# A change to a kernel

A Trainium2 kernel in raw Bass. Each change is traced through the code before it is run; then its result is given, and at the end why.

## The inputs

From the reference program:

~~~python
D_MODEL = 2048
BATCH = 1
SEQ = 256
DEPTH = 1
GDN_HEADS = 8
GDN_HEAD_DIM = 128
GDN_WIDTH = GDN_HEADS * GDN_HEAD_DIM
GDN_CONV = 4
GDN_CHUNK = 64
MOBA_HEADS = 8
MOBA_HEAD_DIM = 128
MOBA_WIDTH = MOBA_HEADS * MOBA_HEAD_DIM
MOBA_BLOCK = 256
MOBA_TOPK = 3
MOBA_Q_CHUNK = 16
REL_BUCKETS = 32
REL_MAX_DIST = 2048
D_FF = ((8 * D_MODEL // 3 + 255) // 256) * 256
PROJ_SPLITS = (GDN_WIDTH,) * 4 + (GDN_HEADS,) * 2 + (MOBA_WIDTH,) * 3 + (D_MODEL,) * 2
D_PROJ = sum(PROJ_SPLITS)
RMS_EPS = 1e-6
NEG_INF = -1e30
DEPTH_2 = 2
N_A = DEPTH_2 // 2
N_B = DEPTH_2 - N_A
A_QK_DIM = 128
A_V_DIM = 2 * A_QK_DIM
A_HEADS = D_MODEL // A_V_DIM
A_WIDTH = A_HEADS * A_V_DIM
B_HEAD_DIM = 128
B_HEADS = D_MODEL // B_HEAD_DIM
B_WIDTH = B_HEADS * B_HEAD_DIM
BLOCK = 128
NEG = -1e30
EPS = 1e-5
DN_ALPHA = (2.0 * DEPTH_2) ** 0.25
DN_BETA = (8.0 * DEPTH_2) ** -0.25
_drawn_inputs = setup_inputs
def setup_inputs(seed=0):
    out = dict(first_inputs(seed))
    for name, value in second_inputs(seed + 1).items():
        if name != "x":
            out[name + "_2"] = value
    return out
def setup_inputs(seed=0):
    import zlib
    import numpy as np
    out = dict(_drawn_inputs(seed))
    spreads = {}
    factors = {'q_norm_w': 4.722,
     'k_norm_w': 4.987,
     'b_mod_2': 5.634,
     'a_lam_q2_2': 2.698,
     'a_lam_k2_2': 8.0,
     'a_subln_g_2': 8.0,
     'kv_b_mod_2': 8.0}
    for name, (base, spread) in spreads.items():
        noise = np.random.default_rng([zlib.crc32(name.encode()), seed]).standard_normal(out[name].shape)
        drawn = base * np.exp(spread * noise) if base else spread * noise
        out[name] = __import__('jax').numpy.asarray(drawn.astype(out[name].dtype))
    for name, factor in factors.items():
        out[name] = (out[name] * factor).astype(out[name].dtype)
    return out
~~~

## The kernel

This version passes the check below. Parts that the changes do not touch are left out, as marked.

~~~python
import math
from contextlib import ExitStack
import numpy as np
import concourse.bass as bass
from concourse import mybir
F32 = mybir.dt.float32
F32R = mybir.dt.float32r
ALU = mybir.AluOpType
ACT = mybir.ActivationFunctionType
AX = mybir.AxisListType
ds = bass.ds
P = 128
T = 256
HALVES = T // P
D = 2048
KD = D // P
H1 = 8
DH = 128
# ... lines 19 to 24 left out
COLS = 512
RING = 4
RMS_EPS = 1e-6
EPS = 1e-5
NEG = -1e30
# ... lines 30 to 33 left out
BUCKETS, MAX_DIST = 32, 2048
IDENT, ONES, CAUSAL, DIST = 0, 128, 256, 384
KEEP_W = 640
FLIP, INCL, LEVELS, RESET, ONEHOT = 0, 128, 256, 1024, 1280
EARLY_W = 1792
LEVEL_SIZES = [1, 2, 4, 8, 16, 32]
MIX_W, FFN_W, CONV_W = 0, 16, 32
QN_W, KN_W, C_VEC, B_MOD = 128, 129, 130, 146
# ... lines 42 to 44 left out
def shape_constants():
# ... lines 46 to 53 left out
    early = np.zeros((P, EARLY_W), np.float32)
# ... lines 55 to 68 left out
class Chain:
    def __init__(self, engine, sem):
        self.engine, self.sem, self.n = engine, sem, 0
    def inc(self, ins):
        ins.then_inc(self.sem, 1)
        self.n = self.n + 1
    def wait(self):
        self.engine.wait_ge(self.sem, self.n)
    def link(self, ins):
        self.inc(ins)
        self.wait()
def block_kernel(nc, x, norm_mix_w, w_in, conv_w, a_log, dt_bias, gdn_o_norm_w, q_norm_w, k_norm_w,
# ... lines 81 to 85 left out
    with ctx:
        at = [16512]
        def place(name, shape, dtype, offset=None):
            nbytes = 4 * int(np.prod(shape[1:]))
            if offset is None:
                offset = at[0]
# ... lines 92 to 100 left out
        small = place("small", [P, 512], F32)
# ... lines 102 to 107 left out
        def slot(name, n, shape, dtype=F32, extra=0):
            return place(name, shape, dtype, region + n * K8 + extra)
        conv_out = slot("conv_out", 0, [P, 3 * H1, T])
# ... lines 111 to 117 left out
        early = slot("early", 14, [P, EARLY_W], extra=0)
# ... lines 119 to 121 left out
        sq = slot("sq", 7, [P, 4, 512])
# ... lines 123 to 132 left out
        gates8 = slot("gates8", 12, [P, 5, T])
        g_rows32 = slot("g_rows32", 12, [P, T], extra=5 * T * 4)
        onorm_bc = slot("onorm_bc", 12, [P, DH], extra=6 * T * 4)
        v_new = half_slot("v_new", 0, [P, HALVES, HG, DH])
# ... lines 137 to 139 left out
        u_gdn = half_slot("u_gdn", 7, [P, HALVES, HG, DH])
        w_t = [slot(f"w_t{g}", 1, [P, HG, T], extra=g * K8 // 2) for g in range(2)]
        inv = [slot(f"inv{g}", 2, [P, HALVES, HG, P], extra=g * K8 // 2) for g in range(2)]
        o_gdn = slot("o_gdn", 13, [P, HALVES, H1, DH])
        z_sb = half_slot("z_sb", 3, [P, HALVES, W1])
        o_sq = slot("o_sq", 7, [P, H1, DH])
# ... lines 146 to 152 stand in the diff
        probs = slot("probs", 11, [P, 4, 3 * P], extra=2048)
        probs_t = slot("probs_t", 12, [P, 2, 3 * P])
        yb_hi = slot("yb_hi", 4, [P, H1, T], F32R)
        yb_lo = slot("yb_lo", 7, [P, H1, T], F32R)
        gates = slot("gates", 0, [P, HALVES, 2 * D])
# ... lines 158 to 160 left out
        hid_lo = slot("hid_lo", 0, [P, KF, T], F32R, extra=KF * T * 4)
# ... lines 162 to 186 left out
        SS, RR, GCOL, BB, EGL, NEGA, ALOG, DTB = 0, 32, 64, 128, 144, 176, 177, 178
        E6, E5, QNS, BFC, MX, SUM, RCP, LAM, RELB, FCOL, CACT = (
            179, 180, 181, 182, 192, 256, 320, 384, 400, 416, 448)
        c_act = small[:, CACT:CACT + KD]
        def sm(col, n=1, p0=0, p1=P):
            return small[p0:p1, col:col + n]
        def over_free(ap, n):
            return ap.unsqueeze(2).broadcast_to([ap.shape[0], ap.shape[1], n])
        def over_heads(ap, n):
            return ap.unsqueeze(1).broadcast_to([ap.shape[0], n, ap.shape[1]])
        ident = keep[:, IDENT:IDENT + P]
        ones = keep[:, ONES:ONES + P]
        bank = [ctx.enter_context(nc.psum_tensor(f"bank{b}", [P, COLS], F32)) for b in range(8)]
        acc = (bank[0:2], bank[2:4])
        TURN, SPARE, MODB = 4, 6, 7
        spill = nc.dram_tensor("spill", (T, 8 * W1), F32).ap()
        gate_scr = nc.dram_tensor("gate_scr", (32, T), F32).ap()
        rel_scr = nc.dram_tensor("rel_scr", (H1, 512), F32).ap()
        f_scr = nc.dram_tensor("f_scr", (H3, T), F32).ap()
        mods = nc.dram_tensor("mods", (MOD_COLS // P, P), F32).ap()
        SPILL_Z, SPILL_QKV, SPILL_GATES = 0, W1, 4 * W1
# ... lines 208 to 226 left out
        def halves(ap2d):
            return ap2d.rearrange("(h p) c -> p h c", p=P)
# ... lines 229 to 232 left out
        drained = (sem("drainedA"), sem("drainedB"))
        turned, turn_hi, turn_free = sem("turned"), sem("turn_hi"), sem("turn_free")
# ... lines 235 to 238 left out
        S = {}
        def signal(name):
            if name not in S:
                S[name] = sem(name)
            return S[name]
# ... lines 244 to 255 left out
        products, unit0, body0, turn0, mod0, cut0 = {}, 0, 0, 0, 0, 0
        for name, bodies, units, turns in PLAN:
# ... lines 258 to 276 left out
        def rest(slots):
            for _ in range(slots):
                yield
# ... lines 280 to 282 left out
        def _(sp):
            loads = signal("vectors_in")
            sp.dma_start(keep[:], keep_const).then_inc(signal("keep_in"), 16)
            sp.dma_start(xs[:], halves(x[0])).then_inc(signal("x_in"), 16)
            for dst, src in vector_rows():
                sp.dma_start(dst, src).then_inc(loads, 16)
            sp.dma_start(early[:], early_const).then_inc(signal("early_in"), 16)
            sp.dma_start(ws_raw[:], w_in[0][:, 4 * W1:4 * W1 + 2 * H1].rearrange("(t p) n -> p t n", p=P)).then_inc(
                signal("ws_in"), 16)
            def load(pr, i, j, w, pair, col):
                if not (isinstance(i, int) and pr.unit0 + i * pr.units + j < RING):
                    sp.wait_ge(lo_done, i * pr.units + (pr.unit0 + j - RING + 1))
                src = w[2 * P * pair:2 * P * (pair + 1), ds(col, COLS)].rearrange("(t p) n -> p t n", p=P)
                sp.dma_start(raw[:, j % RING], src).then_inc(w_landed[j % RING], 16)
# ... lines 297 to 374 left out
        def _(pe):
            def turn(n, src):
                if not isinstance(n, int) or n >= 2:
                    pe.wait_ge(turn_free, n - 1)
# ... lines 379 to 383 left out
            def turn_all(n0, pairs, block_of):
                for q in range(pairs):
                    def src(f, th, q=q):
# ... lines 387 to 389 left out
            def turn_stage(pr, i, x):
                pe.wait_ge(drained[x], i * 2 + 2 * (pr.body0 + 1))
                first = pr.turn0 + (2 * x if pr.turns == 4 else 0)
                for q in range(2):
                    def src(f, th, q=q):
# ... lines 395 to 415 left out
            def mod_reduce(n):
                pe.wait_ge(gemv_step, n * KD + KD)
                pe.matmul(bank[MODB][0:1, :], ones[:, 0:1], gemv_sum[:], start=True, stop=True).then_inc(mod_sum, 1)
# ... lines 419 to 453 left out
            pe.wait_ge(turn_free, 8)
# ... lines 455 to 463 left out
            pr = products["qkv"]
            turned_body("qkv", 0, u_hi, u_lo)
            with pe.Fori(1, pr.bodies) as i:
                turned_body("qkv", i, u_hi, u_lo)
            def four_heads(dst, lhs, rhs, th):
                for h in range(HG):
# ... lines 470 to 495 stand in the diff
                        pe.wait_ge(signal("kv_turn_used"), 4 * hg + g - 1)
                    for h in range(HG):
                        b = conv_out[:, (1 + g // 2) * H1 + HG * hg + h, th * P:(th + 1) * P]
                        ins = pe.transpose(bank[4 + g % 2][:, h * P:(h + 1) * P], b, ident)
                    ins.then_inc(signal("kv_turned"), 1)
                    yield
                yield
                def kq(b, first, th):
                    tok = slice(th * P, (th + 1) * P)
                    for h in range(HG):
                        ins = pe.matmul(bank[b][:, h * P:(h + 1) * P], conv_out[:, H1 + HG * hg + h, tok],
                                        conv_out[:, first + HG * hg + h, tok], start=True, stop=True)
                    return ins
                pe.wait_ge(signal("kv_turn_used"), 4 * hg + 4)
                kq(4, H1, 0)
                kq(5, 0, 0).then_inc(signal("kq"), 1)
# ... lines 512 to 518 stand in the diff
                kq(4, 0, 1).then_inc(signal("kq"), 1)
                yield from rest(3)
                pe.wait_ge(signal("inv_first"), 2 * hg + 2)
                pe.wait_ge(signal("kq_used"), 4 * hg + 4)
                for th in range(HALVES):
                    for h in range(HG):
                        ins = pe.transpose(bank[5 + th][:, h * P:(h + 1) * P], inv_t[:, th, h], ident)
                    ins.then_inc(signal("inv_turned"), 1)
                yield from rest(2)
# ... lines 528 to 562 left out
                for n in range(T // CHUNK):
# ... lines 564 to 583 left out
                    if n == 2:
                        pe.wait_ge(signal("o_copied"), 2 * hg + 1)
# ... lines 586 to 592 left out
                    ins.then_inc(signal("o_sum"), 1)
# ... lines 594 to 596 left out
            for i in range(pr.bodies):
                def due(j, i=i):
                    if i == 0 and j == 3:
                        turn_stage(products["qkv"], products["qkv"].bodies - 1, 1)
                    next(mixer, None)
                plain_body("spill", i, u_hi, u_lo, due)
            for _ in mixer:
                pass
            pe.wait_ge(signal("o_copied"), 4)
            pe.wait_ge(signal("ya_ready"), HALVES)
            pr = products["branch"]
            turn_all(pr.ahead0, H1 // 2, lambda f, th: o_gdn[:, th, f])
# ... lines 609 to 616 stand in the diff
            pe.wait_ge(signal("bias_in"), 16)
            flip = early[:, FLIP:FLIP + P]
            def moba_scores(h):
                if h >= 2:
                    pe.wait_ge(signal("b_exp"), h - 1)
                b = bank[h % 2]
                for o, q, keys, bias in ((b[:, 0:P], 0, P, bias_b[:, h, P:T]), (b[:, P:3 * P], 1, T, bias_b[:, h])):
                    pe.matmul(o, qk_t[:, h, q * P:(q + 1) * P], qk_t[:, H1 + h, 0:keys], start=True, stop=False)
                    ins = pe.matmul(o, flip, bias, start=False, stop=True)
# ... lines 626 to 635 left out
            for h in range(H1):
# ... lines 637 to 644 left out
                pe.matmul(b[:, P:T], qkv_b[:, 1, 2 * H1 + h], pt[:, T:3 * P], start=False, stop=True).then_inc(
# ... lines 646 to 660 left out
            pe.wait_ge(turn_free, pr.turn0 + pr.bodies * pr.turns)
# ... lines 662 to 665 left out
            pe.wait_ge(turn_free, pr.turn0)
# ... lines 667 to 677 left out
            pe.wait_ge(turn_free, pr.turn0 + pr.bodies * pr.turns)
            plain("down", hid_hi, hid_lo)
            def modulated(name, n):
                pr = products[name]
                if n < 2:
                    pe.wait_ge(signal("mod_rows_in"), 16 * (n + 1))
                    r0, r1 = ((0, 48), (48, 128))[n]
                    pe.transpose(bank[SPARE][:, 0:r1 - r0], mod_rows[0:r1 - r0, :], ident[0:r1 - r0, 0:r1 - r0]).then_inc(
# ... lines 686 to 692 left out
                pe.wait_ge(turn_free, pr.turn0)
# ... lines 694 to 721 left out
            def gate_product(name, p, queries, width, parts):
                pr = products[name]
                for i in range(pr.bodies):
                    def due(j, i=i):
# ... lines 726 to 731 left out
                        for h in heads_at(p, slot, 4):
                            if h == 0:
                                pe.wait_ge(turn_free, pr.ahead0)
# ... lines 735 to 739 left out
            def second_out(name, block_of, n):
# ... lines 741 to 744 left out
                pe.wait_ge(turn_free, pr.turn0)
                plain(name, s_hi, s_lo)
            modulated("v2", 0)
            pe.matmul(bank[SPARE][:, 128:130], ones, small[:, LAM:LAM + 2], start=True, stop=True).then_inc(
# ... lines 749 to 781 left out
        def _(act):
            own = Chain(act, act_own)
            def split(pr, i, j):
                n0 = pr.unit0 + RING + j
                s = j % RING
                act.wait_ge(w_landed[s], i * (4 * pr.units) + 16 * (n0 // RING + 1))
                act.wait_ge(w_used, i * pr.units + (n0 - RING + 1))
# ... lines 789 to 829 left out
            def root(n, src, dst, scale, eps_col, what):
                act.activation(dst, src, ACT.Sqrt, bias=sm(eps_col, 1), scale=scale).then_inc(signal(what), 1)
# ... lines 832 to 834 left out
            own.wait()
# ... lines 836 to 847 left out
            def silu_conv(i, q):
                pr = products["qkv"]
                act.wait_ge(turn_free, i * 4 + (pr.turn0 + q + 1))
                blk = conv_out[:, ds(i * H1 + 2 * q, 2)]
                act.activation(blk, blk, ACT.Silu).then_inc(signal("silu_done"), 1)
# ... lines 853 to 867 left out
            def spill_drain(pr, i, x):
# ... lines 869 to 872 left out
                func = ACT.Silu if first < SPILL_QKV else ACT.Copy if first < SPILL_GATES else ACT.Sigmoid
# ... lines 874 to 876 left out
                act.dma_start(halves(spill[:, first:first + COLS]), stage[:, x]).then_inc(out_sem, 16)
            hd = slice(32, 32 + H1)
            four = "p (h c) -> p h c"
            def delta_net():
                act.wait_ge(signal("logits"), 1)
# ... lines 882 to 924 stand in the diff
                rows_of = slice(HG * hg, HG * hg + HG)
                act.dma_start(g_rows[:], bc_rows(gate_scr[H1:2 * H1][rows_of], HG)).then_inc(signal("g_in"), 16)
                act.dma_start(beta_rows[:], bc_rows(gate_scr[0:H1][rows_of], HG)).then_inc(signal("beta_in"), 16)
            def delta_group(hg):
                act.wait_ge(signal("g_in"), 16 * (hg + 1))
                if hg:
                    act.wait_ge(signal("q_decayed"), hg)
                    act.wait_ge(signal("o_sum"), 4 * hg)
                act.activation(exp_g[:], g_rows[:], ACT.Exp)
                act.activation(small[:, EGL + 16 * hg:EGL + 16 * hg + 16].rearrange("p (h n) -> p h n", h=HG),
                               g_rows[:, :, CHUNK - 1:T:CHUNK], ACT.Exp).then_inc(signal("exp_g"), 1)
                yield
                for th in range(HALVES):
                    act.wait_ge(signal("decay_arg"), 2 * hg + th + 1)
                    act.activation(decay[:, th], decay[:, th], ACT.Exp).then_inc(signal("decay_exp"), 1)
# ... lines 940 to 960 left out
                else:
                    act.wait_ge(signal("u_sum"), 4)
                    act.wait_ge(signal("spilledA"), 16)
                    act.wait_ge(signal("spilledB"), 16)
                    act.dma_start(z_sb[:], halves(spill[:, SPILL_Z:SPILL_Z + W1])).then_inc(signal("z_in"), 16)
                    act.dma_start(onorm_bc[:], bc_vector(gdn_o_norm_w[0])).then_inc(signal("onorm_in"), 16)
                yield from rest(6)
                for th in range(HALVES):
                    act.wait_ge(signal("o_sum"), 4 * hg + 2 * th + 2)
                    act.copy(o_gdn[:, th, HG * hg:HG * hg + HG], bank[6][:].rearrange(four, h=HG)).then_inc(
                        signal("o_copied"), 1)
                    yield from rest(6 if th == 0 else 1)
            pr = products["spill"]
            mixer = delta_net()
            for i in range(pr.bodies):
                def between(j, i=i):
                    if i == 0:
                        silu_before(j, products["qkv"].bodies - 1)
                    next(mixer, None)
                body("spill", i, spill_drain, between)
            for _ in mixer:
                pass
# ... lines 983 to 1008 stand in the diff
                               ACT.Copy, scale=sm(QNS) if q < H1 // 2 else cols[:, KN_W:KN_W + 1]).then_inc(turn_free, 1)
            def exps(p, a, src, dst):
                act.wait_ge(signal(p + "_max"), a + 1)
                c = 2 * a
                act.activation(dst[:, 0:P], src[:, 0:P], ACT.Exp, bias=sm(MX + c), accum_out=sm(SUM + c))
                act.activation(dst[:, P:3 * P], src[:, P:3 * P], ACT.Exp, bias=sm(MX + c + 1),
                               accum_out=sm(SUM + c + 1)).then_inc(signal(p + "_exp"), 1)
# ... lines 1016 to 1020 left out
            def yb_high(h):
                act.wait_ge(signal("b_out"), h + 1)
                act.copy(yb_hi[:, h], bank[TURN + h % 2][:, 0:T]).then_inc(signal("yb_high"), 1)
            for h in range(H1):
                exps("b", h, bank[h % 2], probs[:, h % 4])
                if h >= 1:
                    copy_turned("b", h - 1, probs_t)
                if h >= 2:
                    yb_high(h - 2)
            copy_turned("b", H1 - 1, probs_t)
# ... lines 1031 to 1036 stand in the diff
                    his_of_stage(products["branch"], i, 0, mix_hi)
            body("branch", 0, nothing)
            with act.Fori(1, pr.bodies) as i:
                body("branch", i, nothing, lambda j: mixed_high(j, i - 1))
            mixed_high(2, pr.bodies - 1)
            with act.Fori(0, products["w_out"].bodies) as i:
# ... lines 1043 to 1046 left out
            for th in range(HALVES):
                own.inc(act.activation(xn2[:, th], xs[:, th], ACT.Square, accum_out=sm(SS + th)))
            own.wait()
# ... lines 1050 to 1075 left out
            def out_of_turn(pr, i, q, dst, scale):
                act.wait_ge(turned, i * 4 + (pr.turn0 + q + 1))
                act.activation(dst[:, ds(i * 8 + 2 * q, 2)], bank[TURN + q % 2][:].rearrange("p (f t) -> p f t", f=2),
                               ACT.Copy, scale=scale).then_inc(turn_free, 1)
# ... lines 1080 to 1126 left out
            def gate_product(name, p, queries, width, parts):
                pr = products[name]
                for i in range(pr.bodies):
                    def between(j, i=i):
# ... lines 1131 to 1139 left out
                        for h in heads_at(p, slot, 7):
# ... lines 1141 to 1146 left out
                            if p == "d":
                                own.wait()
# ... lines 1149 to 1152 left out
            act.activation(sm(LAM, 2), bank[SPARE][:, 128:130], ACT.Exp).then_inc(signal("lam_exp"), 1)
# ... lines 1154 to 1170 left out
            act.activation(zf_sb[0:H3, 0], zf_sb[0:H3, 0], ACT.Ln, bias=1.0).then_inc(signal("forget_log"), 1)
# ... lines 1172 to 1183 left out
        def _(dve):
# ... lines 1185 to 1202 left out
            def lo_of_turn(n, parity, dst, hi, scale_col=None):
# ... lines 1204 to 1213 left out
                ins.then_inc(turn_free, 1)
            def los_of_stage(pr, i, x, dst, hi):
                for q in range(2):
                    at_ = ds(i * 4 + 2 * q, 2)
                    lo_of_turn(i * pr.turns + (pr.cut0 + q), q, dst[:, at_], hi[:, at_])
            def normed_rows(n, dst, src):
                dve.wait_ge(signal("root_x"), n)
                own.link(dve.reciprocal(sm(RR, HALVES), sm(RR, HALVES)))
                for th in range(HALVES):
                    dve.tensor_scalar(dst[:, th], src[:, th], sm(RR + th), None, ALU.mult).then_inc(signal("xn_ready"), 1)
# ... lines 1224 to 1248 left out
            def conv_pair(pr, i, q):
# ... lines 1250 to 1252 left out
                for tap in range(TAPS - 1, -1, -1):
                    s = TAPS - 1 - tap
                    for f in range(2):
                        src = b[:, f * T:(f + 1) * T]
# ... lines 1257 to 1265 left out
                ins.then_inc(turn_free, 1)
# ... lines 1267 to 1284 left out
            hd = slice(32, 32 + H1)
            four = "p (h c) -> p h c"
            def delta_net():
                logits = bank[SPARE][hd, 0:T]
                dve.wait_ge(signal("logits"), 1)
                dve.tensor_scalar(gates8[hd, 0], logits, sm(DTB, 1, 32, 40), 0.0, ALU.add, ALU.min).then_inc(
                    signal("logits_read"), 1)
                dve.tensor_scalar(gates8[hd, 1], logits, sm(DTB, 1, 32, 40), 0.0, ALU.add, ALU.max).then_inc(
                    signal("logits_read"), 1)
                dve.wait_ge(signal("logits_read"), 2)
                dve.tensor_tensor(gates8[hd, 0], gates8[hd, 0], gates8[hd, 1], ALU.subtract).then_inc(signal("softplus_arg"), 1)
                yield from rest(2)
                dve.wait_ge(signal("softplus_log"), 1)
                own.link(dve.tensor_tensor(gates8[hd, 1], gates8[hd, 1], gates8[hd, 0], ALU.add))
                own.link(dve.tensor_scalar(gates8[hd, 1], gates8[hd, 1], sm(NEGA, 1, 32, 40), -1.0, ALU.mult, ALU.mult))
                dve.wait_ge(signal("early_in"), 16)
                own.link(dve.tensor_tensor_scan(gates8[hd, 2], early[hd, RESET:RESET + T], gates8[hd, 1], 0.0, ALU.mult, ALU.add))
                by_chunk = gates8[hd, 2].rearrange("h (n c) -> h n c", c=CHUNK)
# ... lines 1303 to 1339 stand in the diff
            def delta_group(hg):
                own.wait()
                dve.wait_ge(signal("g_in"), 16 * (hg + 1))
                if hg:
                    dve.wait_ge(signal("o_sum"), 4 * hg)
                for th in range(HALVES):
                    own.link(dve.tensor_tensor(decay[:, th], g_rows[:, :, th * P:(th + 1) * P],
                                               over_free(per_token(th, 1, hg), P), ALU.subtract))
# ... lines 1348 to 1366 left out
                for th in range(HALVES):
                    yield
                    own.wait()
# ... lines 1370 to 1382 left out
                for th in range(HALVES):
                    own.link(level(0, th))
                    dve.tensor_tensor(inv_t[:, th], over_heads(ident, HG), l_level[:, th], ALU.subtract).then_inc(
# ... lines 1386 to 1432 left out
                for n in range(1, T // CHUNK):
# ... lines 1434 to 1439 left out
                    if n < T // CHUNK - 1:
                        end = small[:, EGL + 16 * hg:EGL + 16 * hg + 16].rearrange("p (h n) -> p h n", h=HG)[:, :, n:n + 1]
                        if n >= 2:
                            dve.wait_ge(signal("o_sum"), 4 * hg + n)
# ... lines 1444 to 1446 left out
                        dve.tensor_tensor(state[:, new], state[:, new], bank[5][:].rearrange(four, h=HG), ALU.add).then_inc(
# ... lines 1448 to 1454 left out
            for i in range(products["spill"].bodies):
                def between(j, i=i):
                    if i == 0:
                        conv_before(j, products["qkv"].bodies - 1)
                    next(mixer, None)
                body("spill", i, nothing, between)
            for _ in mixer:
                pass
# ... lines 1463 to 1480 stand in the diff
                own.link(dve.tensor_reduce(sm(c + 1), src[:, P:3 * P], AX.X, ALU.max))
                dve.tensor_scalar(sm(c, 2), sm(c, 2), -1.0, None, ALU.mult).then_inc(signal(p + "_max"), 1)
            def over_sums(p, a, dst):
                c = 2 * a
                dve.wait_ge(signal(p + "_exp"), a + 1)
                own.link(dve.reciprocal(sm(RCP + c, 2), sm(SUM + c, 2)))
                dve.tensor_scalar(dst[:, 0:P], dst[:, 0:P], sm(RCP + c), None, ALU.mult)
                return dve.tensor_scalar(dst[:, P:3 * P], dst[:, P:3 * P], sm(RCP + c + 1), None, ALU.mult)
            def yb_low(h):
                dve.wait_ge(signal("yb_high"), h + 1)
                dve.tensor_tensor(yb_lo[:, h], bank[TURN + h % 2][:, 0:T], yb_hi[:, h].bitcast(F32), ALU.subtract).then_inc(
# ... lines 1492 to 1503 left out
            def branch_drain(pr, i, x):
# ... lines 1505 to 1507 left out
                if x == 1:
                    dve.wait_ge(drained[1], i * 2 + 2 * (pr.body0 + 1))
                    for th in range(HALVES):
                        dve.tensor_tensor(stage[:, 0, th], stage[:, 0, th], stage[:, 1, th], ALU.add).then_inc(
# ... lines 1512 to 1515 left out
            body("branch", 0, branch_drain)
            with dve.Fori(1, pr.bodies) as i:
                body("branch", i, branch_drain, lambda j: mixed_low(j, i - 1))
            mixed_low(2, pr.bodies - 1)
            def add_to_x(pr, i, x):
                for th in range(HALVES):
                    c = xs[:, th, ds(i * (2 * COLS) + x * COLS, COLS)]
                    dve.tensor_tensor(c, c, acc[x][th][:], ALU.add).then_inc(drained[x], 1)
# ... lines 1524 to 1543 left out
            def modulated(name, n):
                pr = products[name]
                if n < 2:
                    r0, r1 = ((0, 48), (48, 128))[n]
                    dve.wait_ge(signal("modc_sum"), n + 1)
                    bias = B_MOD + r0
# ... lines 1550 to 1559 left out
                for q in range(8):
                    dve.wait_ge(turned, pr.ahead0 + q + 1)
# ... lines 1562 to 1570 left out
                    dve.tensor_tensor(s_lo[:, 2 * q:2 * q + 2], stage[:, x, 0].rearrange("p (f t) -> p f t", f=2),
                                      s_hi[:, 2 * q:2 * q + 2].bitcast(F32), ALU.subtract).then_inc(turn_free, 1)
# ... lines 1573 to 1577 left out
            def residual_drain(pr, i, x):
                for th in range(HALVES):
                    at_ = ds(i * (2 * COLS) + x * COLS, COLS)
                    dve.tensor_tensor(stage[:, x, th], acc[x][th][:], gate_bc[:, at_], ALU.mult).then_inc(drained[x], 1)
                dve.wait_ge(drained[x], i * 2 + 2 * (pr.body0 + 1))
                for th in range(HALVES):
                    c = xs[:, th, ds(i * (2 * COLS) + x * COLS, COLS)]
                    dve.scalar_tensor_tensor(out=c, in0=c, scalar=ALPHA, in1=stage[:, x, th], op0=ALU.mult,
                                             op1=ALU.add).then_inc(signal("x_mixed"), 1)
            def layer_tail(name, layer, last):
# ... lines 1588 to 1603 left out
                for th in range(HALVES):
# ... lines 1605 to 1608 left out
                    dve.tensor_tensor(xs[:, th], xs[:, th], lnb_bc[:], ALU.add).then_inc(signal("ln_out"), 1)
            dist = keep[:, DIST:DIST + T]
            def alibi(a):
# ... lines 1612 to 1617 left out
                dve.scalar_tensor_tensor(out=s[:, P:3 * P], in0=dist, scalar=slope, in1=b[:, P:3 * P], op0=ALU.mult,
                                         op1=ALU.add).then_inc(signal("d_biased"), 1)
# ... lines 1620 to 1639 left out
            def decayed(h):
# ... lines 1641 to 1646 left out
                dve.scalar_tensor_tensor(out=s[:, P:3 * P], in0=b[:, P:3 * P], scalar=sm(FCOL + H3 + h), in1=f_rows[:, h],
                                         op0=ALU.add, op1=ALU.subtract).then_inc(signal("f_biased"), 1)
                dve.wait_ge(signal("f_biased"), h + 1)
                maxima("f", h, s)
            def gate_outputs(pr, c, width):
                n = pr.body0 + c // 2
                dve.wait_ge(drained[c % 2], 2 * (n + 1))
                own.wait()
# ... lines 1655 to 1713 left out
            dve.tensor_tensor_scan(zf_sb[0:H3, 0], keep[0:H3, ONES:ONES + 1].broadcast_to([H3, T]), zf_sb[0:H3, 1], 0.0,
                                   ALU.mult, ALU.add).then_inc(signal("f_ready"), 1)
# ... lines 1716 to 1727 left out
def kernel(**inputs):
# ... lines 1729 to 1731 left out
    keep, early = shape_constants()
# ... lines 1733 to 1742 left out
~~~

## The check

Each version is built for the chip and then run in the instruction-level simulator with its race detector on. The run must end, and the outputs must be finite and agree with the reference within bounds. A version can fail by a data race, a semaphore race, a deadlock, NaN or inf, wrong values, a read of memory that it has not written, or a refusal by the build. The simulator fills memory that was never written with NaN and refuses most reads of bytes that still belong to an earlier tile. The race detector takes semaphore waits and drains, with what follows from them, as order. Queue order serves between TensorE's matmuls and transposes, except in the row-tile case below; on another engine it does not order a compute instruction's write after an earlier compute instruction's read, whatever the distance. It also counts as data races, when nothing orders them, two engines on one PSUM bank and 32-partition quadrant, reads included; two matmuls from different row tiles of one tiling mode into one bank and quadrant; and two Pool instructions in which different Q7 cores both read or both write the same 16 partitions, the cores being counted from each operand's start partition. A wait on an engine's compute instruction covers its earlier compute instructions. Most reads of SBUF or PSUM bytes last written under another tensor's name are refused, padding included.

## Change 1, to the kernel above

~~~diff
--- before.py
+++ after.py
@@ -146,7 +146,7 @@
         ya_hi = slot("ya_hi", 5, [P, H1, T], F32R)
         ya_lo = slot("ya_lo", 6, [P, H1, T], F32R)
         qkv_b = slot("qkv_b", 0, [P, HALVES, 3 * H1, DH])
-        sq_b = slot("sq_b", 7, [P, 2 * H1, DH])
+        sq_b = slot("sq_b", 11, [P, 2 * H1, DH], extra=2048)
         qk_t = slot("qk_t", 8, [P, 2 * H1, T])
         bias_b = slot("bias_b", 10, [P, H1, T])
         rel_rows = slot("rel_rows", 11, [P, 512])
@@ -470,26 +470,31 @@
                     ins = pe.matmul(dst[:, h * P:(h + 1) * P], lhs[:, th, h], rhs[:, th, h], start=True, stop=True)
                 return ins
             def delta_net():
-                yield from rest(8)
-                pe.wait_ge(turn_free, products["branch"].ahead0)
+                yield from rest(2)
+                pe.wait_ge(signal("logits_read"), 2)
+                pe.wait_ge(signal("softplus_log"), 1)
                 for r in range(8):
                     pe.wait_ge(signal("sq_done"), r + 1)
-                    if r >= 2:
-                        pe.wait_ge(signal("root_done"), r - 1)
-                    pe.matmul(bank[4 + r % 2][:], ones, sq[:, r % 4], start=True, stop=True).then_inc(signal("sq_sum"), 1)
+                    if r:
+                        pe.wait_ge(signal("root_done"), r)
+                    pe.matmul(bank[SPARE][:], ones, sq[:, r % 4], start=True, stop=True).then_inc(signal("sq_sum"), 1)
                     if r == 5:
                         pe.wait_ge(signal("rows32_in"), 16)
-                        pe.wait_ge(signal("logits_read"), 2)
+                        pe.wait_ge(turn_free, products["branch"].ahead0)
                         for th in range(HALVES):
-                            ins = pe.transpose(bank[SPARE][:, th * 32:(th + 1) * 32], g_rows32[0:32, th * P:(th + 1) * P],
+                            ins = pe.transpose(bank[TURN][:, th * 32:(th + 1) * 32], g_rows32[0:32, th * P:(th + 1) * P],
                                                ident[0:32, 0:32])
                         ins.then_inc(signal("gcols_sum"), 1)
-                    yield
-                yield from rest(2)
+                    yield from rest(2)
+                pe.wait_ge(signal("gcols_ready"), 1)
                 for hg in range(2):
                     yield from delta_group(hg)
+                yield
+                pe.wait_ge(signal("o_copied"), 4)
+                pe.matmul(bank[SPARE][0:H1, 0:T], small[0:BUCKETS, RELB:RELB + H1], early[0:BUCKETS, ONEHOT:ONEHOT + T],
+                          start=True, stop=True).then_inc(signal("rel_sum"), 1)
             def delta_group(hg):
-                pe.wait_ge(signal("normed"), 8)
+                pe.wait_ge(signal("normed"), 8 if hg else 6)
                 for g in range(4):
                     th = g % 2
                     if g >= 2:
@@ -512,7 +517,7 @@
                 yield
                 if hg:
                     pe.wait_ge(signal("o_copied"), 2 * hg)
-                pe.wait_ge(signal("gcols_ready"), 1)
+                pe.wait_ge(signal("root_done"), 8)
                 kq(6, H1, 1)
                 yield
                 pe.wait_ge(signal("kq_used"), 4 * hg + 1)
@@ -609,8 +614,6 @@
             pe.wait_ge(signal("o_copied"), 4)
             pe.wait_ge(drained[0], 2 * pr.body0)
             pe.wait_ge(drained[1], 2 * pr.body0)
-            pe.matmul(bank[SPARE][0:H1, 0:T], small[0:BUCKETS, RELB:RELB + H1], early[0:BUCKETS, ONEHOT:ONEHOT + T],
-                      start=True, stop=True).then_inc(signal("rel_sum"), 1)
             pe.wait_ge(signal("qkb_normed"), HALVES)
             turn_all(pr.ahead0 + H1 // 2, H1, lambda f, th: qkv_b[:, th, f])
             pe.wait_ge(turn_free, pr.turn0)
@@ -882,43 +885,65 @@
                 own.inc(act.activation(gates8[0:H1, 0], bank[SPARE][0:H1, 0:T], ACT.Sigmoid))
                 own.link(act.activation(sm(NEGA, 1, 32, 40), sm(ALOG, 1, 32, 40), ACT.Exp))
                 yield
-                act.wait_ge(signal("softplus_arg"), 1)
-                own.link(act.activation(gates8[hd, 0], gates8[hd, 0], ACT.Exp))
-                act.activation(gates8[hd, 0], gates8[hd, 0], ACT.Ln, bias=1.0).then_inc(signal("softplus_log"), 1)
-                yield from rest(2)
-                act.wait_ge(signal("g_summed"), 1)
-                own.inc(act.activation(gates8[hd, 3], gates8[hd, 3], ACT.Exp))
-                own.link(act.activation(gates8[hd, 4], gates8[hd, 2], ACT.Exp))
-                for n, src in enumerate((gates8[0:H1, 0], gates8[hd, 2], gates8[hd, 3], gates8[hd, 4])):
-                    act.dma_start(gate_scr[n * H1:(n + 1) * H1, :], src).then_inc(signal("gates_out"), 16)
-                yield from rest(3)
-                act.wait_ge(signal("gates_out"), 64)
-                act.dma_start(g_rows32[0:32, :], gate_scr).then_inc(signal("rows32_in"), 16)
-                yield
-                act.wait_ge(signal("silu_done"), 4 * products["qkv"].bodies)
-                for r in range(10):
-                    if r < 8:
-                        if r >= 4:
-                            act.wait_ge(signal("normed"), r - 3)
-                        act.activation(sq[:, r % 4], conv_out[:, 2 * r:2 * r + 2].rearrange("p b t -> p (b t)"),
-                                       ACT.Square).then_inc(signal("sq_done"), 1)
-                    if r >= 2:
-                        act.wait_ge(signal("sq_sum"), r - 1)
-                        root(r, bank[4 + r % 2][:], sq[:, (r - 2) % 4], 1.0, E6, "root_done")
-                    if r == 9:
+                for at_ in range(1, 18):
+                    if at_ == 1:
+                        act.wait_ge(signal("softplus_arg"), 1)
+                        own.link(act.activation(gates8[hd, 0], gates8[hd, 0], ACT.Exp))
+                        act.activation(gates8[hd, 0], gates8[hd, 0], ACT.Ln, bias=1.0).then_inc(signal("softplus_log"), 1)
+                    if at_ == 4:
+                        act.wait_ge(signal("g_summed"), 1)
+                        own.inc(act.activation(gates8[hd, 3], gates8[hd, 3], ACT.Exp))
+                        own.link(act.activation(gates8[hd, 4], gates8[hd, 2], ACT.Exp))
+                        for n, src in enumerate((gates8[0:H1, 0], gates8[hd, 2], gates8[hd, 3], gates8[hd, 4])):
+                            act.dma_start(gate_scr[n * H1:(n + 1) * H1, :], src).then_inc(signal("gates_out"), 16)
+                    if at_ == 8:
+                        act.wait_ge(signal("gates_out"), 64)
+                        act.dma_start(g_rows32[0:32, :], gate_scr).then_inc(signal("rows32_in"), 16)
                         rows_in(0)
+                    if at_ % 2:
+                        r = at_ // 2
+                        if r >= 1:
+                            act.wait_ge(signal("sq_sum"), r)
+                            root(r, bank[SPARE][:], sq[:, (r - 1) % 4], 1.0, E6, "root_done")
+                        if r < 8:
+                            act.wait_ge(signal("silu_done"), r + 1)
+                            if r >= 4:
+                                act.wait_ge(signal("normed"), r - 3)
+                            act.activation(sq[:, r % 4], conv_out[:, 2 * r:2 * r + 2].rearrange("p b t -> p (b t)"),
+                                           ACT.Square).then_inc(signal("sq_done"), 1)
                     yield
-                yield
                 for hg in range(2):
                     yield from delta_group(hg)
+                act.wait_ge(signal("o_sum"), 8)
+                act.wait_ge(signal("spilledA"), 64)
+                act.wait_ge(signal("spilledB"), 64)
+                act.dma_start(qkv_b[:].rearrange("p h b c -> p h (b c)"), halves(spill[:, SPILL_QKV:SPILL_GATES])).then_inc(
+                    signal("qkvb_in"), 16)
+                act.wait_ge(signal("o_copied"), 4)
+                act.activation(o_sq[:], o_gdn[:, 0], ACT.Square).then_inc(signal("o_sq"), 1)
+                yield from rest(2)
+                act.wait_ge(signal("o_ss"), 1)
+                root(0, sm(SS, H1), sm(RR, H1), 1.0 / DH, E6, "root_o")
+                act.activation(o_sq[:], o_gdn[:, 1], ACT.Square).then_inc(signal("o_sq"), 1)
+                yield
+                act.wait_ge(signal("rel_ready"), 2)
+                act.dma_start(rel_scr, rel_rows[0:H1, :]).then_inc(signal("rel_out"), 16)
+                yield from rest(2)
+                act.wait_ge(signal("rel_out"), 16)
+                act.dma_start(bias_b[:], bass.AP(rel_scr.tensor, rel_scr.offset, [[1, P], [512, H1], [1, T]])).then_inc(
+                    signal("bias_in"), 16)
+                yield
+                act.wait_ge(signal("o_ss"), 2)
+                root(0, sm(SS + H1, H1), sm(RR + H1, H1), 1.0 / DH, E6, "root_o")
+                yield
+                act.wait_ge(signal("qkvb_in"), 16)
                 for th in range(HALVES):
                     if th:
-                        act.wait_ge(signal("o_ss"), th)
-                    act.wait_ge(signal("o_copied"), 4)
-                    act.activation(o_sq[:], o_gdn[:, th], ACT.Square).then_inc(signal("o_sq"), 1)
-                    yield from rest(4 if th else 2)
-                    act.wait_ge(signal("o_ss"), th + 1)
-                    root(0, sm(SS + th * H1, H1), sm(RR + th * H1, H1), 1.0 / DH, E6, "root_o")
+                        act.wait_ge(signal("qkb_ss"), th)
+                    act.activation(sq_b[:], qkv_b[:, th, 0:2 * H1], ACT.Square).then_inc(signal("qkb_sq"), 1)
+                    yield from rest(2)
+                act.wait_ge(signal("qkb_ss"), HALVES)
+                root(0, sm(MX, 4 * H1), sm(SUM, 4 * H1), 1.0 / DH, E6, "root_qkb")
             def rows_in(hg):
                 if hg:
                     act.wait_ge(signal("u_sum"), 2 * hg)
@@ -983,26 +1008,8 @@
             pr = products["branch"]
             for q in range(H1 // 2):
                 hi_of_turn(pr.ahead0 + q, (pr.ahead0 + q) % 2, ya_hi[:, 2 * q:2 * q + 2])
-            act.wait_ge(signal("ya_ready"), HALVES)
-            act.wait_ge(signal("o_sum"), 8)
-            act.wait_ge(signal("spilledA"), 16 * products["spill"].bodies)
-            act.wait_ge(signal("spilledB"), 16 * products["spill"].bodies)
-            act.dma_start(qkv_b[:].rearrange("p h b c -> p h (b c)"), halves(spill[:, SPILL_QKV:SPILL_GATES])).then_inc(
-                signal("qkvb_in"), 16)
-            act.wait_ge(signal("rel_ready"), 2)
-            act.dma_start(rel_scr, rel_rows[0:H1, :]).then_inc(signal("rel_out"), 16)
-            act.wait_ge(signal("rel_out"), 16)
-            act.dma_start(bias_b[:], bass.AP(rel_scr.tensor, rel_scr.offset, [[1, P], [512, H1], [1, T]])).then_inc(
-                signal("bias_in"), 16)
-            act.wait_ge(signal("qkvb_in"), 16)
-            for th in range(HALVES):
-                if th:
-                    act.wait_ge(signal("qkb_ss"), th)
-                act.activation(sq_b[:].rearrange("p b c -> p (b c)"), qkv_b[:, th, 0:2 * H1].rearrange(
-                    "p b c -> p (b c)"), ACT.Square).then_inc(signal("qkb_sq"), 1)
-            act.wait_ge(signal("qkb_ss"), HALVES)
-            root(0, sm(SS, 4 * H1), sm(RR, 4 * H1), 1.0 / DH, E6, "root_qkb")
             n0 = pr.ahead0 + H1 // 2
+            act.wait_ge(turn_free, n0)
             for q in range(H1):
                 act.wait_ge(turned, n0 + q + 1)
                 act.activation(qk_t[:, 2 * q:2 * q + 2], bank[TURN + (n0 + q) % 2][:].rearrange("p (f t) -> p f t", f=2),
@@ -1031,6 +1038,8 @@
             yb_high(H1 - 2)
             yb_high(H1 - 1)
             act.wait_ge(signal("yb_done"), H1)
+            act.wait_ge(signal("spilledA"), 16 * products["spill"].bodies)
+            act.wait_ge(signal("spilledB"), 16 * products["spill"].bodies)
             act.dma_start(gates[:], halves(spill[:, SPILL_GATES:8 * W1])).then_inc(signal("gates_in"), 16)
             def mixed_high(j, i):
                 if j == 2:
@@ -1303,37 +1312,71 @@
                 dve.tensor_tensor(gates8[hd, 3].rearrange("h (n c) -> h n c", c=CHUNK),
                                   by_chunk[:, :, CHUNK - 1:CHUNK].broadcast_to([H1, T // CHUNK, CHUNK]), by_chunk,
                                   ALU.subtract).then_inc(signal("g_summed"), 1)
-                yield from rest(8)
+                yield
                 for r in range(8):
                     dve.wait_ge(signal("root_done"), r + 1)
                     own.link(dve.reciprocal(sq[:, r % 4], sq[:, r % 4]))
                     blk = conv_out[:, 2 * r:2 * r + 2].rearrange("p b t -> p (b t)")
                     dve.scalar_tensor_tensor(out=blk, in0=blk, scalar=SCALE if r < 4 else 1.0, in1=sq[:, r % 4],
                                              op0=ALU.mult, op1=ALU.mult).then_inc(signal("normed"), 1)
-                    if r == 4:
+                    if r == 5:
                         dve.wait_ge(signal("gcols_sum"), 1)
-                        dve.tensor_copy(small[:, GCOL:GCOL + 64], bank[SPARE][:, 0:64]).then_inc(signal("gcols_ready"), 1)
+                        dve.tensor_copy(small[:, GCOL:GCOL + 64], bank[TURN][:, 0:64]).then_inc(signal("gcols_ready"), 1)
                         dve.wait_ge(signal("gcols_ready"), 1)
                         for th in range(HALVES):
                             own.inc(dve.tensor_tensor(sm(BB + th * H1, H1), per_token(th, 0), per_token(th, 3), ALU.mult))
-                    yield
+                    yield from rest(2 if r < 7 else 1)
                 for hg in range(2):
                     yield from delta_group(hg)
-                yield
+                dve.memset(rel_rows[0:H1, T:2 * T], NEG).then_inc(signal("rel_ready"), 1)
                 dve.wait_ge(signal("onorm_in"), 16)
                 dve.wait_ge(signal("z_in"), 16)
-                for th in range(HALVES):
+                def squares(th):
                     dve.wait_ge(signal("o_sq"), th + 1)
                     dve.tensor_reduce(sm(SS + th * H1, H1), o_sq[:], AX.X, ALU.add).then_inc(signal("o_ss"), 1)
-                    yield from rest(2)
+                def over_root(th):
                     dve.wait_ge(signal("root_o"), th + 1)
                     own.link(dve.reciprocal(sm(RR + th * H1, H1), sm(RR + th * H1, H1)))
-                    own.link(dve.tensor_tensor(o_gdn[:, th], o_gdn[:, th], over_free(sm(RR + th * H1, H1), DH), ALU.mult))
-                    yield
-                    own.link(dve.tensor_tensor(o_gdn[:, th], o_gdn[:, th], over_heads(onorm_bc[:], H1), ALU.mult))
-                    yield
+                    own.inc(dve.tensor_tensor(o_gdn[:, th], o_gdn[:, th], over_free(sm(RR + th * H1, H1), DH), ALU.mult))
+                def weighted(th):
+                    own.wait()
+                    own.inc(dve.tensor_tensor(o_gdn[:, th], o_gdn[:, th], over_heads(onorm_bc[:], H1), ALU.mult))
+                def gated(th):
+                    own.wait()
                     dve.tensor_tensor(o_gdn[:, th], o_gdn[:, th], z_sb[:, th].rearrange("p (h c) -> p h c", c=DH),
                                       ALU.mult).then_inc(signal("ya_ready"), 1)
+                def squares_b(th):
+                    dve.wait_ge(signal("qkb_sq"), th + 1)
+                    dve.tensor_reduce(sm(MX + th * 2 * H1, 2 * H1), sq_b[:], AX.X, ALU.add).then_inc(signal("qkb_ss"), 1)
+                yield
+                squares(0)
+                yield
+                dve.wait_ge(signal("rel_sum"), 1)
+                dve.tensor_copy(rel_rows[0:H1, 0:T], bank[SPARE][0:H1, 0:T]).then_inc(signal("rel_ready"), 1)
+                yield
+                squares(1)
+                over_root(0)
+                yield
+                weighted(0)
+                yield
+                gated(0)
+                yield from rest(2)
+                over_root(1)
+                yield
+                weighted(1)
+                squares_b(0)
+                yield
+                gated(1)
+                yield
+                squares_b(1)
+                yield from rest(2)
+                dve.wait_ge(signal("root_qkb"), 1)
+                own.link(dve.reciprocal(sm(SUM, 4 * H1), sm(SUM, 4 * H1)))
+                for th in range(HALVES):
+                    b = qkv_b[:, th, 0:2 * H1]
+                    dve.tensor_tensor(b, b, over_free(sm(SUM + th * 2 * H1, 2 * H1), DH), ALU.mult).then_inc(
+                        signal("qkb_normed"), 1)
+                    yield
             def per_token(th, what, hg=None):
                 n = GCOL + 32 * th + H1 * what
                 return small[:, n:n + H1] if hg is None else small[:, n + HG * hg:n + HG * hg + HG]
@@ -1463,18 +1506,6 @@
             pr = products["branch"]
             for q in range(H1 // 2):
                 lo_of_turn(pr.cut_ahead0 + q, (pr.ahead0 + q) % 2, ya_lo[:, 2 * q:2 * q + 2], ya_hi[:, 2 * q:2 * q + 2])
-            dve.memset(rel_rows[0:H1, T:2 * T], NEG).then_inc(signal("rel_ready"), 1)
-            dve.wait_ge(signal("rel_sum"), 1)
-            dve.tensor_copy(rel_rows[0:H1, 0:T], bank[SPARE][0:H1, 0:T]).then_inc(signal("rel_ready"), 1)
-            for th in range(HALVES):
-                dve.wait_ge(signal("qkb_sq"), th + 1)
-                dve.tensor_reduce(sm(SS + th * 2 * H1, 2 * H1), sq_b[:], AX.X, ALU.add).then_inc(signal("qkb_ss"), 1)
-            dve.wait_ge(signal("root_qkb"), 1)
-            own.link(dve.reciprocal(sm(RR, 4 * H1), sm(RR, 4 * H1)))
-            for th in range(HALVES):
-                b = qkv_b[:, th, 0:2 * H1]
-                dve.tensor_tensor(b, b, over_free(sm(RR + th * 2 * H1, 2 * H1), DH), ALU.mult).then_inc(
-                    signal("qkb_normed"), 1)
             def maxima(p, a, src):
                 c = MX + 2 * a
                 own.inc(dve.tensor_reduce(sm(c), src[:, 0:P], AX.X, ALU.max))
~~~

### Trace

1. Hunks in order.
   - Placement: `sq_b` moves from slot 7 to slot 11 plus 2048 bytes.
   - PE `delta_net`: norm sums go to bank SPARE (6), gate columns to bank TURN (4), and the `rel_sum` product joins the mixer. The first group waits `normed` 6.
   - PE `kq(6, ...)` now waits `root_done` 8.
   - The old PE `rel_sum` is removed.
   - ACT `delta_net`: a loop over `at_`, an earlier `rows_in(0)`, then a tail with the `qkv_b` load, squares and bias DMAs.
   - ACT branch part: that block is removed and `turn_free` n0 added. The gates load gains full `spilledA/B` waits.
   - DVE `delta_net`: respaced norms, `gcols` from bank 4, and a tail with `rel_rows`, the output norm and the `qkv_b` norm. The old DVE block is removed.

2. Call numbering of the norm stage, where call k is the k-th `next(mixer)` counted from 0. ACT runs at_=k at call k, so square r falls at 2r+1 and root r at 2r+3. PE sums r at 2+2r. DVE has three calls before r=0, so r falls at 3+2r.
   - r=0: square at 1, sum at 2, root at 3, reciprocal at 3.
   - r=4: the square at 9 waits `normed` 1, made by DVE at 3. The sum at 10 waits `root_done` 4, made at 9.
   - r=7: square at 15, sum at 16, root at 17, DVE at 17.
   - Groups then begin at call 18 on each engine. The old counts were PE 8+8+2, ACT 1+2+3+1+10+1 and DVE 2+8+8, all 18. No wait in this stage points forward.

3. Bank 6 hazards. Its first sum follows `logits_read` 2 for the DVE reads. The ACT sigmoid of `bank[SPARE][0:H1]` is older on ACT than `softplus_log`, which PE waits for. Later sums wait `root_done` r, the reader of sum r-1. `kq(6, H1, 1)` waits `root_done` 8, so the last root read is closed.

4. Bank 4 hazards. The `gcols` transposes come at PE call 12, after `turn_stage` at j=3 and after `turn_free` reaches `ahead0`. DVE copies `bank[TURN][:, 0:64]` after `gcols_sum`. PE waits `gcols_ready` 1 before group 0 transposes into bank 4. That moved wait closes the reuse.

5. Ring `sq`. Root r-1 writes `sq[(r-1) % 4]` after `sq_sum` r, so PE has read it. Square 4 reuses entry 0 after `normed` 1, when DVE has used the reciprocal. Square 7 waits `normed` 4 for entry 3. All four entries are ordered.

6. Is `normed` 6 enough for group 0? g=0,1 transpose key heads 0-3, which are conv pairs r=4,5, and `normed` 6 covers these. Queries 0-3 are r=0,1. g=2,3 read the v blocks, normalised by nobody but passed through Silu.
   - The ACT wait for all 12 `silu_done` is gone; squares wait at most 8. Does anything still order v's Silu before PE?
   - In the passing code ACT reached the wait for 12 at call 7, waiting on its own increments. All twelve were therefore issued by then, and `silu_before` is unchanged.
   - `normed` 6 needs `root_done` 6, an ACT instruction at call 13, later than those Silus. A wait on an engine's compute instruction covers its earlier compute instructions, so v is ordered.

7. Gate rows. `gates_out` 64 precedes both the `g_rows32` load and `rows_in(0)`, now at call 8. The `rows32_in` wait on PE is at call 12. The places of `g_rows` and `beta_rows` are in left-out lines, so what lay there at call 8 cannot be read.

8. ACT tail, from its call A. `o_sum` 8 precedes the DMA into `qkv_b` (slots 0-2, 24576 bytes), so PE is finished with `conv_out`, `w_t` and `inv`.
   - The spill covers 8192 columns, 1024 per body: z is body 0, qkv bodies 1-3, gates 4-7. The threshold 64 is four DMAs on each semaphore, exactly z and qkv.
   - Could a fifth DMA's increments fill a short count? The Trainium skill's DMA page warns of this for two in flight on one semaphore. `stage[:, x]` is reused each body, so a drain must await the earlier DMA before rewriting it; its waits are left out.
   - Could ACT reach 64 before issuing the fourth? That needs the groups to end before about call 64; part of their length is left out. Two groups starting at 18, each with several rests of 6, 3 and 2, make a later end likely.
   - The gates load waits for all bodies.

9. Tail handshakes, with DVE from D and PE from Q.
   - ACT square 0 at A; DVE `squares(0)` at D+1.
   - PE `rel_sum` at Q+1 after `o_copied` 4; DVE copy at D+2; ACT waits `rel_ready` 2 at A+3.
   - ACT root 0 and square 1 at A+2, after `o_ss` 1, so `o_sq` is not overwritten early. DVE uses both at D+3.
   - ACT root 1 at A+6; DVE `over_root(1)` at D+7.
   - ACT `sq_b` squares at A+7 and A+9; DVE reductions at D+8 and D+10. The second square waits `qkb_ss` 1.
   - ACT root at A+11; DVE at D+12. No cycle appears if the groups end together, as before.

10. Same-engine DVE chains. `over_root` ends in `own.inc`; `weighted` and `gated` begin with `own.wait()`. `weighted(1)` has `squares_b(0)` behind it, and `gated(1)` still waits the count. `ya_ready` stays two increments.

11. Statistics columns. MX+0..31 is 192..223 and SUM+0..31 is 256..287, apart from SS/RR 0..47, still in use by the output norm. Later `maxima` on DVE follows `root_qkb`, so MX is free.

12. Bytes of `sq_b`: 8192, from slot 11 + 2048 to slot 12 + 2048, taking K8 = 8192. `rel_rows` is the first 2048 of slot 11, disjoint. `gates8` loses its first 2048 bytes after `gates_out`. `g_rows32` begins at 5120 and `onorm_bc` at 6144, both clear. `probs` overwrites `sq_b` only after its reductions.

13. Is the early `dve.memset(rel_rows[0:H1, T:2 * T], NEG)` safe? It has no wait for `o_sum` 8, unlike `qkv_b`. It touches slot 11 on partitions 0-7, bytes 1024-2047. A PE operand of the last chunk there would race. The slot 11 tenants and the end of DVE's group are left out, so this stays open. The `bias_b` DMA into slot 10 does follow `o_sum` 8.
    - `u_hi` and `u_lo` are live until the spill product ends. `qk_t`, `ya_hi` and `ya_lo` (slots 8-9, 5, 6) are still written only after it; ACT's `turn_free` n0 precedes `qk_t`. Whether slots 10 and 11 are free of `u` is also unseen.

14. Removed waits. PE's `rel_sum` had stood behind `drained`, but bank 6 is no accumulator; `o_copied` 4 is its real reader and is kept. PE still waits `qkb_normed` 2 before turning `qkv_b`, which implies `qkvb_in`.

15. Weighing: no printed line gives a certain fault. The riskiest access is the unguarded `rel_rows` memset, a possible data race if slot 11 is still read by PE; no printed line closes it. Next is v's Silu, closed by `pe.wait_ge(signal("normed"), 8 if hg else 6)` through `root_done`. The call schedule matches throughout, so the forecast is a pass with that reservation.

Verdict before the run: it passes the check (chance of passing: 66 in 100).

### Result

The version passed the check.

## Why change 1 passed

A near version failed with a data race:

~~~text
RaceCondition: Single-core race (core 0)
READ(spill) without proper synchronization with prior op WRITE(spill) that updates spilledA to 128, but this READ only waited on spilledA >= 112. Both are SDMA packets (numbered per (queue, engine) ring, over the whole run, in the order their producers registered them): prior is packets on HWDGE queue of Activation (qActDynamicHW) engines 0,1,2,3,4,5,6,7,8,9,10,11,12,13,14,15 (#38 on engine 0); current is packets on HWDGE queue of Activation (qActDynamicHW) engines 0,1,2,3,4,5,6,7,8,9,10,11,12,13,14,15 (#40 on engine 0): same ring (engine 0), but no packet from #38 up to (not including) #40 ca [cut]
[cut]
~~~

From that version to this one:

~~~diff
--- before.py
+++ after.py
@@ -1039,4 +1039,6 @@
             yb_high(H1 - 1)
             act.wait_ge(signal("yb_done"), H1)
+            act.wait_ge(signal("spilledA"), 16 * products["spill"].bodies)
+            act.wait_ge(signal("spilledB"), 16 * products["spill"].bodies)
             act.dma_start(gates[:], halves(spill[:, SPILL_GATES:8 * W1])).then_inc(signal("gates_in"), 16)
             def mixed_high(j, i):
~~~

Easiest to break was the load of `gates`. In the kernel before the change, ACT waited `16 * products["spill"].bodies` on `spilledA` and `spilledB` before loading `qkv_b`, and that also covered the later `gates` load. The change moves the `qkv_b` load into the mixer with a threshold of 64: four bodies of 1024 columns, z and qkv, out of eight. The gate columns are written by bodies 4 to 7, so `gates` needs its own waits. The two added before `act.dma_start(gates[:], ...)` restore 16 * 8 = 128.

The near version lacks only those two lines. Its message says the write of `spill` raises `spilledA` to 128, while the read waited only for 112, seven DMAs. The pair is likely the last body's `spilledA` store and the `gates` load. The 112 likely comes from a wait in the left-out part of `spill_drain`.

Both DMAs are on ACT's queue and the message puts them on the same rings. The Trainium skill's DMA page says that the same engine and queue do not order a read after an earlier DMA's write; only the full completion count does. That rule and the message decide the case. On a chip the last gate columns could be stale (not run).

The trace in hindsight. The forecast was right. Step 8 decides it: it splits the spill into bodies 0, 1-3 and 4-7, finds 64 exact for `qkv_b`, and closes with "The gates load waits for all bodies". It gives that one short line, never noting that the old full waits before `qkv_b` had covered `gates`, and step 15 ranks the `rel_rows` memset as riskiest instead. The pass settles, for the simulator's run, the doubts of step 7 (`g_rows`, `beta_rows` loaded at call 8), step 8 (64 reached without a stall, a short count filled early) and step 13 (slots 10 and 11). Steps 7, 8 and 13 rested on left-out lines; the group length in step 8 was a guess.

To carry over. When a full-count wait before one DMA load is lowered because the load moves earlier, list every later load of the same DRAM buffer that relied on it and check that each has its own full completion count, since a shared DMA queue does not order a read after an earlier write.
